# A change to a kernel

A Trainium2 kernel in raw Bass. Each change is traced through the code before it is run; then its result is given, and at the end why.

## The inputs

From the reference program:

~~~python
D_MODEL = 1024
BATCH = 1
SEQ = 256
DEPTH = 2
GRID_W = 64
NA_HEADS = 8
NA_HEAD_DIM = 64
NA_WIDTH = NA_HEADS * NA_HEAD_DIM
NA_KH_MAX = 8
NA_KW = 16
FN_GROUPS = 8
FN_GROUP_DIM = 64
FN_WIDTH = FN_GROUPS * FN_GROUP_DIM
LRU_BLOCKS = 8
LRU_BLOCK_DIM = 64
LRU_WIDTH = LRU_BLOCKS * LRU_BLOCK_DIM
LRU_C = 8.0
CONV_W = 4
CONV_PAD_LEFT = 2
N_BRANCH = 3
BRANCH_WIDTH = 512
SPLITS = [NA_WIDTH, 2 * NA_WIDTH, 3 * NA_WIDTH, 3 * NA_WIDTH + FN_WIDTH,
          3 * NA_WIDTH + FN_WIDTH + LRU_WIDTH, 3 * NA_WIDTH + FN_WIDTH + 2 * LRU_WIDTH]
IN_COLS = 3 * NA_WIDTH + FN_WIDTH + 2 * LRU_WIDTH + N_BRANCH * D_MODEL
D_FF = 3 * D_MODEL
N_EXPERTS = 8
TOP_K = 2
D_FF_EXPERT = D_FF // TOP_K
N_DENSE = (DEPTH + 1) // 2
N_MOE = DEPTH // 2
RMS_EPS = 1e-6
kernel_name = 'hybrid_na_fnet_rglru_moe_encoder'
_drawn_inputs = setup_inputs
def setup_inputs(seed: int = 0) -> dict:
    key = jax.random.key(seed)
    ks = jax.random.split(key, 24)
    f32 = jnp.float32
    def nrm(kk, shape, scale):
        return jax.random.normal(kk, shape, f32) * scale
    a_c = jax.random.uniform(ks[11], (DEPTH, 2, LRU_WIDTH), f32, 0.9, 0.999)
    a_base = a_c ** (1.0 / LRU_C)
    lru_lambda = jnp.log(a_base) - jnp.log1p(-a_base)
    return {
        'x': nrm(ks[0], (BATCH, SEQ, D_MODEL), 1.0),
        'norm_mix_g': 1.0 + nrm(ks[1], (DEPTH, D_MODEL), 0.02),
        'w_in': nrm(ks[2], (DEPTH, D_MODEL, IN_COLS), D_MODEL ** -0.5),
        'b_in': nrm(ks[3], (DEPTH, IN_COLS), 0.02),
        'na_rpb': nrm(ks[4], (DEPTH, NA_HEADS, 2 * NA_KH_MAX - 1, 2 * NA_KW - 1), 0.02),
        'conv_w': nrm(ks[5], (DEPTH, CONV_W, LRU_WIDTH), CONV_W ** -0.5),
        'conv_b': nrm(ks[6], (DEPTH, LRU_WIDTH), 0.02),
        'lru_wa': nrm(ks[7], (DEPTH, 2, LRU_BLOCKS, LRU_BLOCK_DIM, LRU_BLOCK_DIM), LRU_BLOCK_DIM ** -0.5),
        'lru_ba': nrm(ks[8], (DEPTH, 2, LRU_WIDTH), 0.02),
        'lru_wx': nrm(ks[9], (DEPTH, 2, LRU_BLOCKS, LRU_BLOCK_DIM, LRU_BLOCK_DIM), LRU_BLOCK_DIM ** -0.5),
        'lru_bx': nrm(ks[10], (DEPTH, 2, LRU_WIDTH), 0.02),
        'lru_lambda': lru_lambda,
        'w_branch': nrm(ks[12], (DEPTH, N_BRANCH, BRANCH_WIDTH, D_MODEL), BRANCH_WIDTH ** -0.5),
        'w_out': nrm(ks[13], (DEPTH, D_MODEL, D_MODEL), D_MODEL ** -0.5),
        'norm_ffn_g': 1.0 + nrm(ks[14], (DEPTH, D_MODEL), 0.02),
        'ffn_w_gu': nrm(ks[15], (N_DENSE, D_MODEL, 2 * D_FF), D_MODEL ** -0.5),
        'ffn_w_down': nrm(ks[16], (N_DENSE, D_FF, D_MODEL), D_FF ** -0.5),
        'router_w': nrm(ks[17], (N_MOE, D_MODEL, N_EXPERTS), D_MODEL ** -0.5),
        'moe_w_gu': nrm(ks[18], (N_MOE, N_EXPERTS, D_MODEL, 2 * D_FF_EXPERT), D_MODEL ** -0.5),
        'moe_w_down': nrm(ks[19], (N_MOE, N_EXPERTS, D_FF_EXPERT, D_MODEL), D_FF_EXPERT ** -0.5),
        'final_g': 1.0 + nrm(ks[20], (D_MODEL,), 0.02),
    }
def setup_inputs(seed=0):
    import zlib
    import numpy as np
    out = dict(_drawn_inputs(seed))
    spreads = {}
    factors = {'na_rpb': 14.599, 'lru_ba': 26.001, 'lru_bx': 7.631, 'final_g': 8.692}
    for name, (base, spread) in spreads.items():
        noise = np.random.default_rng([zlib.crc32(name.encode()), seed]).standard_normal(out[name].shape)
        drawn = base * np.exp(spread * noise) if base else spread * noise
        out[name] = __import__('jax').numpy.asarray(drawn.astype(out[name].dtype))
    for name, factor in factors.items():
        out[name] = (out[name] * factor).astype(out[name].dtype)
    return out
~~~

## The kernel

This version passes the check below. Parts that the changes do not touch are left out, as marked.

~~~python
import math
from contextlib import ExitStack
import numpy as np
import concourse.bass as bass
from concourse import mybir
F32 = mybir.dt.float32
F32R = mybir.dt.float32r
U32 = mybir.dt.uint32
I32 = mybir.dt.int32
ALU = mybir.AluOpType
ACT = mybir.ActivationFunctionType
AX_X = mybir.AxisListType.X
GELU_C = math.sqrt(2 / math.pi)
P = 128
SEQ, D = 256, 1024
TT = SEQ // P
KC = D // P
# ... lines 18 to 22 left out
BC = BR // P
IN_COLS = 3 * BR + BR + 2 * BR + 3 * D
D_FF = 3 * D
E, FE = 8, D_FF // 2
# ... lines 27 to 32 left out
RAW_MOE = 18
RH = 4
AHEAD = RH - 1
# ... lines 36 to 42 left out
U_MIX = U_IN + U_BR + U_OUT
FF_STEPS = D_FF // 512
U_FF = 12 * FF_STEPS
# ... lines 46 to 48 left out
BASE_FF = U_MIX
BASE_MOE = 2 * U_MIX + U_FF
AT_F1, AT_F2, AT_LF, AT_LB, AT_GELU, AT_ATT = 8, 12, 16, 25, 34, 28
# ... lines 52 to 59 stand in the diff
    i = np.arange(P)
    c[:, C_ID:C_ID + P] = np.eye(P)
    c[:, C_TRI:C_TRI + P] = i[:, None] < i[None, :]
    c[:, C_ONE:C_ONE + P] = 1.0
    c[:, C_IOTA:C_IOTA + P] = i
# ... lines 65 to 72 left out
    c[:, C_MASK:C_MASK + GRID_W] = np.where(inside, 0.0, NEG)
    s = np.arange(P + 1)
    for t in range(TT):
        a = 2 * np.pi * (((t * P + i)[:, None] * s[None, :]) % SEQ) / SEQ
        at = C_DFT + t * SEQ
# ... lines 78 to 83 stand in the diff
          moe_w_down, final_g, consts, out):
    with ExitStack() as ctx:
        def sb(name, shape, dt=F32):
            return ctx.enter_context(nc.sbuf_tensor(name, shape, dt))
        def sem(name):
            return ctx.enter_context(nc.semaphore(name))
        raw = sb("raw", [P, RAW, UNIT])
# ... lines 91 to 99 left out
        hn = gflat[:, 0:TT * D].rearrange("p (t d) -> p t d", t=TT)
        junk = gflat[:, TT * D:2 * TT * D].rearrange("p (t d) -> p t d", t=TT)
        rows_in = gflat[:, 5 * D:5 * D + 2 * P].rearrange("p (a b) -> p a b", a=2)
        xrow = gflat[:, 2 * D:3 * D]
        xt_full = gflat[:, 4 * D:6 * D]
        xt_3d = xt_full.rearrange("p (c s) -> p c s", c=KC)
# ... lines 106 to 118 left out
        p_t = sb("p_t", [P, 2, 2, SEQ])
        pt_t = sb("pt_t", [P, 2, SEQ])
        cst = sb("cst", [P, C_COLS])
        col = sb("col", [P, 192])
        col2 = sb("col2", [P, 120])
        small = sb("small", [P, 200])
        wlru = sb("wlru", [P, 2, 2, BC, HD])
        rw = sb("rw", [P, KC, E])
        g_t = sb("g_t", [P, 3, FIRST_SLOTS], F32R)
        g_lhs = [g_t[:, t:t + 2, :].rearrange("p a s -> p (a s)") for t in range(TT)]
        gc_t = sb("gc_t", [P, TT, FIRST_SLOTS])
        gw_t = sb("gw_t", [P, TT, FIRST_SLOTS])
# ... lines 131 to 136 stand in the diff
        cflat = conv_t[:, :, :].rearrange("p c s -> p (c s)")
        ident = cst[:, C_ID:C_ID + P]
        tri = cst[:, C_TRI:C_TRI + P]
        ones = cst[:, C_ONE:C_ONE + P]
# ... lines 141 to 152 left out
        logit = small[:, 16:32].rearrange("p (t e) -> p t e", t=TT)
        top8 = small[:, 32:48].rearrange("p (t e) -> p t e", t=TT)
        oh1 = small[:, 48:64].rearrange("p (t e) -> p t e", t=TT)
        oh2 = small[:, 64:80].rearrange("p (t e) -> p t e", t=TT)
        mask = small[:, 80:104].rearrange("p (t e) -> p t e", t=TT)
        comb = small[:, 104:128].rearrange("p (t e) -> p t e", t=TT)
        pos = small[:, 128:152].rearrange("p (t e) -> p t e", t=TT)
        wtop = small[:, 152:168].rearrange("p (t e) -> p t e", t=TT)
        cnt = small[:, 168:176]
        cmax = small[:, 176:177]
        slot_w = small[:, 177:178]
        idxf = small[:, 180:184].rearrange("p (t e) -> p t e", t=TT)
# ... lines 165 to 168 left out
        yhf = yh[:, :, :].rearrange("p c s -> p (c s)")
        ylf = yl[:, :, :].rearrange("p c s -> p (c s)")
        xhf = xh[:, :, :].rearrange("p c s -> p (c s)")
        xlf = xl[:, :, :].rearrange("p c s -> p (c s)")
        raw_full = [sem(f"raw_full{i}") for i in range(RAW)]
        mix_full = [sem(f"mix_full{i}") for i in range(RAW_MOE - RAW)]
        hi_done, lo_done, unit_used = sem("hi_done"), sem("lo_done"), sem("unit_used")
        ident_in, const_in, vec_in, rw_in = sem("ident_in"), sem("const_in"), sem("vec_in"), sem("rw_in")
        x_in = [sem(f"x_in{t}") for t in range(TT)]
        bias_in = [sem(f"bias_in{hp}") for hp in range(HEADS // 2)]
        wlru_in, row_in = sem("wlru_in"), sem("row_in")
        vec_t, col_ok, lam_act, col2_ok, zeroed = sem("vec_t"), sem("col_ok"), sem("lam_act"), sem("col2_ok"), sem("zeroed")
        eps_ok, bias_ok = sem("eps_ok"), sem("bias_ok")
        h_ready, squares, rms_ok, normed = sem("h_ready"), sem("squares"), sem("rms_ok"), sem("normed")
        xt_ps, xh_ok, xl_ok, acc_first = sem("xt_ps"), sem("xh_ok"), sem("xl_ok"), sem("acc_first")
        evac_a, evac_d = sem("evac_a"), sem("evac_d")
        f1_ps, ut_a, ut_d, f2_ps, yb_full, yb_h, yb_l = sem("f1_ps"), sem("ut_a"), sem("ut_d"), sem("f2_ps"), sem("yb_full"), sem("yb_h"), sem("yb_l")
        conv_ok, lru_ps, lru_tanh, lru_dec, mult_in, mult_ok, scanned = (
            sem("conv_ok"), sem("lru_ps"), sem("lru_tanh"), sem("lru_dec"), sem("mult_in"), sem("mult_ok"), sem("scanned"))
        gelu_in, gelu_t, yc_ok, yc_h, yc_l = sem("gelu_in"), sem("gelu_t"), sem("yc_ok"), sem("yc_h"), sem("yc_l")
        s_ps, s_max, p_exp, p_norm, pt_ps, pt_ok, av_ps, ya_h, ya_l = (
            sem("s_ps"), sem("s_max"), sem("p_exp"), sem("p_norm"), sem("pt_ps"), sem("pt_ok"), sem("av_ps"), sem("ya_h"), sem("ya_l"))
# ... lines 191 to 200 stand in the diff
        out_ok, stored = sem("out_ok"), sem("stored")
        dve_link, act_link = sem("dve_link"), sem("act_link")
        ACT_EVACS = [g not in (UF, V) for g in GROUPS] + [False] * len(BRANCHES)
# ... lines 204 to 212 left out
        def place(u):
            if u < BASE_MOE:
                return raw[:, u % RAW, :], raw_full[u % RAW], 16 * (u // RAW + 1)
            turn, j = (u - BASE_MOE) // RAW_MOE, (u - BASE_MOE) % RAW_MOE
# ... lines 217 to 221 left out
        def _(sp):
# ... lines 223 to 247 left out
            def load_vectors():
# ... lines 249 to 257 left out
                sp.dma_start(cst[:, P:], consts[:, P:]).then_inc(const_in, 16)
                sp.dma_start(rw[:, :, :], router_w[0].rearrange("(c p) e -> p c e", p=P)).then_inc(rw_in, 16)
            def mixer(l):
# ... lines 261 to 263 left out
                k = 0
                for g in GROUPS:
                    for r in range(4):
# ... lines 267 to 273 stand in the diff
                        load(BASE_MIX[l], k, square(w_branch[l, b], r, dg))
                        k += 1
                for r in range(U_OUT):
# ... lines 277 to 295 left out
            def experts(p):
                base = BASE_MOE + p * E * U_EX
                if p == 0:
                    sp.wait_ge(lo_done, BASE_MOE)
# ... lines 300 to 313 left out
            sp.dma_start(cst[:, 0:P], consts[:, 0:P]).then_inc(ident_in, 16)
# ... lines 315 to 320 left out
            sp.wait_ge(cnt_ok, 1)
# ... lines 322 to 324 left out
            for t in range(TT):
                sp.wait_ge(out_ok, t + 1)
                sp.dma_start(out[0, t * P:(t + 1) * P, :], hn[:, t, :]).then_inc(stored, 16)
            sp.wait_ge(stored, 16 * TT)
        @block.gpsimd
        def _(pool):
            def load_row(src, offset, read=None, count=0):
                if read is not None:
                    pool.wait_ge(read, count)
                pool.dma_start(row[:, :], bass.AP(src.tensor, offset, [[0, P], [1, D]])).then_inc(row_in, 16)
            def mask_tables(l, hp):
# ... lines 336 to 339 left out
                pool.tensor_tensor(bias_t[:, n * hp:n * hp + n, :], bias_t[:, n * hp:n * hp + n, :], m,
                                   ALU.add).then_inc(bias_ok, 1)
            def mixer(l):
# ... lines 343 to 345 left out
                load_row(norm_ffn_g, l * D, evac_d, evacs(DVE_EVACS, l, GROUPS.index(V)))
# ... lines 347 to 349 left out
            load_row(norm_mix_g, D, normed, 2 * TT * 2)
            mixer(1)
            load_row(final_g, 0, normed, 2 * TT * 4)
# ... lines 353 to 358 stand in the diff
            def link(ins):
                links[0] += 1
                ins.then_inc(act_link, 1)
                act.wait_ge(act_link, links[0])
            def hi(base, k, i=0, per=0):
                u = base + k
                ring = RAW_MOE if u >= BASE_MOE else RAW
                src, arrived, count = place(u)
                act.wait_ge(arrived, 16 * (per // ring) * i + count)
                if u >= RH:
                    act.wait_ge(unit_used, i * per + (u - RH + 1))
                act.activation(w_hi[:, u % RH, :], src, ACT.Copy).then_inc(hi_done, 1)
# ... lines 371 to 374 left out
            def norm(n, t):
                if n == 0:
                    act.wait_ge(x_in[t], 16)
                else:
                    act.wait_ge(h_ready, TT * (n - 1) + t + 1)
                act.activation(junk[:, t, :], h[:, t, :], ACT.Square, accum_out=ss[:, t:t + 1]).then_inc(squares, 1)
                act.wait_ge(squares, TT * n + t + 1)
                act.activation(rms[:, t:t + 1], ss[:, t:t + 1], ACT.Sqrt, scale=1.0 / D,
                               bias=eps_t[:, 0:1]).then_inc(rms_ok, 1)
            def norm_hi(n, t, b):
                act.wait_ge(xt_ps, 4 * n + 2 * t + b + 1)
# ... lines 386 to 559 left out
            def experts(p):
# ... lines 561 to 565 left out
                def weighted_g(e):
                    act.wait_ge(g_ok, e + ((E + 1) * p + 1))
# ... lines 568 to 571 left out
                    ins.then_inc(gw_ok, 1)
                def gather_rows(n, e):
                    act.wait_ge(gr_ps, e * 2 + (2 * n + 1))
                    act.activation(xrow[:, 0:512], ps[:, 6, :], ACT.Copy).then_inc(xr_a, 1)
                def gather_hi(n, e):
                    for b in range(2):
                        act.wait_ge(gth_ps, e * 2 + (2 * n + b + 1))
                        act.activation(xg_h[:, 512 * b:512 * b + 512], ps[:, 6 + b, :], ACT.Copy).then_inc(xgh_ok, 1)
                def rows_hi(n, e):
                    act.wait_ge(unit_used, e * U_EX + (B + (E * U_EX if n % (E + 1) == 0 else 0)))
                    for b in range(2):
                        ins = act.activation(ys_h[:, 512 * b:512 * b + 512], ps[:, 4 + b, :], ACT.Copy,
                                             scale=slot_w)
                        ins.then_inc(ysh_ok, 1)
                def product_hi(e, s):
                    act.wait_ge(at_ps, e * FE_STEPS + at_count(p, s))
                    o = 2048 + 512 * (s % 2)
                    act.activation(yhf[:, o:o + 512], ps[:, 2 * (s % 2), :], ACT.Copy).then_inc(ah_ok, 1)
                if p == 0:
# ... lines 591 to 604 stand in the diff
                    for k in range(AHEAD):
# ... lines 606 to 612 stand in the diff
                def turn(e, last):
                    rows_hi((E + 1) * p + 1, e)
                    for k in range(AHEAD, U_EX + AHEAD):
                        if k < U_EX or not last:
                            hi(B, k, e, U_EX)
                        if k == 4 + AHEAD:
                            silu(e, 0)
                        if k == 11 + AHEAD:
                            product_hi(e, 0)
                        if k == 7 + AHEAD:
                            weighted_g(e)
                        if k == 12 + AHEAD:
                            silu(e, 1)
                        if k == 16 + AHEAD:
                            act.wait_ge(gt_ps, e + (E * p + 1))
                            act.activation(gt_t[:, :], ps[:, 6, 0:P], ACT.Copy).then_inc(gt_ok, 1)
                            act.activation(weighted, ps[:, 6, P:2 * P], ACT.Copy, accum_out=slot_w).then_inc(gt_ok, 1)
                        if k == 20 + AHEAD:
# ... lines 631 to 638 stand in the diff
                            product_hi(e, 2)
                with act.Fori(0, E - 1) as e:
                    turn(e, False)
                turn(E - 1, True)
# ... lines 643 to 647 left out
            act.wait_ge(cnt_ok, 1)
# ... lines 649 to 655 left out
        def _(dve):
            links = [0]
            most = []
            def link(ins):
                links[0] += 1
                ins.then_inc(dve_link, 1)
                dve.wait_ge(dve_link, links[0])
            def lo(base, k, i=0, per=0):
                u = base + k
                dve.wait_ge(hi_done, i * per + (u + 1))
                dve.tensor_tensor(w_lo[:, u % RH, :], place(u)[0],
                                  w_hi[:, u % RH, :].bitcast(F32), ALU.subtract).then_inc(lo_done, 1)
            def norm(n, t):
                dve.wait_ge(rms_ok, TT * n + t + 1)
                link(dve.reciprocal(rinv[:, t:t + 1], rms[:, t:t + 1]))
                if t == 0:
                    dve.wait_ge(row_in, 16 * ({0: 0, 1: 2, 2: 3, 3: 5, 4: 6}[n] + 1))
                for half in range(2):
                    q = slice(512 * half, 512 * half + 512)
                    ins = dve.scalar_tensor_tensor(out=hn[:, t, q], in0=h[:, t, q], scalar=rinv[:, t:t + 1],
                                                   in1=row[:, q], op0=ALU.mult, op1=ALU.mult)
                    if n < 4:
                        ins.then_inc(normed, 1)
                if n == 4:
                    ins.then_inc(out_ok, 1)
            def norm_lo(n, t, b):
                dve.wait_ge(xh_ok, 4 * n + 2 * t + b + 1)
                at = (slice(None), slice(4 * b, 4 * b + 4), slice(P * t, P * t + P))
                dve.tensor_tensor(xl[at], ps[:, 4 + 2 * t + b, :].rearrange("p (c s) -> p c s", c=4),
                                  xh[at].bitcast(F32), ALU.subtract).then_inc(xl_ok, 1)
            def add_acc(n, end, t):
                if t == 0:
                    dve.wait_ge(acc_first, n)
                else:
                    dve.wait_ge(unit_used, end)
                for half in range(2):
                    ins = dve.tensor_tensor(h[:, t, 512 * half:512 * half + 512], ps[:, 4 + 2 * t + half, :],
                                            h[:, t, 512 * half:512 * half + 512], ALU.add)
                ins.then_inc(h_ready, 1)
            def enter(n, B):
                add_acc(n, B, 0)
# ... lines 697 to 705 stand in the diff
                for b in range(2):
                    norm_lo(n, 1, b)
            def set_up_columns():
# ... lines 709 to 718 left out
                dve.tensor_scalar(lam_w[:, 5, :], col[:, O_LAM:O_LAM + 16], -1.0, 0.0, ALU.mult, ALU.max).then_inc(col_ok, 1)
            def set_up_decay():
# ... lines 721 to 734 left out
                dve.tensor_scalar(col2[:, O_NSP:O_NSP + 16], lam_w[:, 4, :], -4.0, None, ALU.mult).then_inc(col2_ok, 1)
            def mixer(l):
# ... lines 737 to 750 left out
                for k in range(U_MIX):
# ... lines 752 to 806 left out
                    if k == AT_F2:
# ... lines 808 to 814 left out
                        half = lru[:, 2, :].rearrange("p (m s) -> p m s", m=BC)
# ... lines 816 to 925 left out
                    for dg in range(2):
                        if k == U_IN + 6 * (dg + 1) + 1:
                            for b in range(2):
                                dve.wait_ge(mh_ok, 4 * l + 2 * dg + b + 1)
                                at = 1024 * dg + 512 * b
                                dve.scalar_tensor_tensor(out=xlf[:, at:at + 512], in0=gflat[:, at:at + 512], scalar=0.5,
                                                         in1=xhf[:, at:at + 512].bitcast(F32), op0=ALU.mult,
                                                         op1=ALU.subtract).then_inc(ml_ok, 1)
                    if RH <= k + AHEAD < U_MIX:
                        lo(B, k + AHEAD)
            def product(n, b_u, u_end, i=0, per=0, units=0):
# ... lines 937 to 939 left out
                for b in range(2):
                    dve.wait_ge(silu_ok, 2 * i * per + (2 * n - 1 + b))
                    dve.tensor_tensor(prod_t[:, 512 * b:512 * b + 512], ps[:, b_u + b, :],
                                      silu_t[:, 512 * b:512 * b + 512], ALU.mult).then_inc(prod_ok, 1)
            def step_lo(n, i=0, per=0, at=0):
                for b in range(2):
                    dst = slice(at + 512 * b, at + 512 * b + 512)
                    dve.wait_ge(ah_ok, 2 * i * per + (2 * n - 1 + b))
                    dve.tensor_tensor(ylf[:, dst], prod_t[:, 512 * b:512 * b + 512], yhf[:, dst].bitcast(F32),
                                      ALU.subtract).then_inc(al_ok, 1)
            def turned_lo():
                for t in range(TT):
                    at = (slice(None), slice(0, 4), slice(P * t, P * t + P))
                    dve.wait_ge(ah_ok, t + 1)
                    dve.tensor_tensor(yl[at], ps[:, 4 + t, :].rearrange("p (c s) -> p c s", c=4), yh[at].bitcast(F32),
                                      ALU.subtract).then_inc(al_ok, 1)
# ... lines 956 to 978 left out
            def build_g(p, e):
                for t in range(TT):
                    o = C_IOTA + FIRST_SLOTS * p
                    ins = dve.tensor_scalar(g_t[:, 2 * t, :], cst[:, o:o + FIRST_SLOTS],
                                            pos[:, t, bass.ds(e, 1)], mask[:, t, bass.ds(e, 1)],
                                            ALU.is_equal, ALU.mult)
                ins.then_inc(g_ok, 1)
            def experts(p):
                B = BASE_MOE + p * E * U_EX
                def product_rows(s, e):
# ... lines 989 to 993 left out
                    dve.tensor_tensor(prod_t[:, 0:512], ps[:, 2 * (s % 2) + 1, :], silu_t[:, 0:512],
                                      ALU.mult).then_inc(prod_ok, 1)
                def product_lo(s, e):
                    dve.wait_ge(ah_ok, e * FE_STEPS + ff_count(p, 0, s))
# ... lines 998 to 1003 stand in the diff
                def gather_lo(n, e):
                    for b in range(2):
                        dve.wait_ge(xgh_ok, e * 2 + (2 * n + b + 1))
                        dve.tensor_tensor(xg_l[:, 512 * b:512 * b + 512], ps[:, 6 + b, :],
                                          xg_h[:, 512 * b:512 * b + 512].bitcast(F32), ALU.subtract).then_inc(xgl_ok, 1)
                def rows_lo(n, e):
                    for b in range(2):
                        dve.wait_ge(ysh_ok, e * 2 + (2 * (n - 1) + b + 1))
                        dve.scalar_tensor_tensor(out=ys_l[:, 512 * b:512 * b + 512], in0=ps[:, 4 + b, :], scalar=slot_w,
                                                 in1=ys_h[:, 512 * b:512 * b + 512].bitcast(F32), op0=ALU.mult,
                                                 op1=ALU.subtract).then_inc(ysl_ok, 1)
                def scatter_add(n, e, qs=range(4)):
                    for q in qs:
                        half, t = q // 2, q % 2
                        dve.wait_ge(sc_ps, e * 4 + (4 * (n - 1) + q + 1))
# ... lines 1019 to 1045 stand in the diff
                        if k == 31:
                            product_rows(2, e)
                        if k < U_EX or not last:
                            lo(B, k, e, U_EX)
                        if last and p == 0 and k == 5:
                            most.append(dve.value_load(cnt_i[0:1, 0:1], min_val=0, max_val=SEQ))
                        if k == 11:
                            product_rows(0, e)
                        if k in (12, 13):
# ... lines 1055 to 1068 stand in the diff
                            product_lo(2, e)
                with dve.Fori(0, E - 1) as e:
                    turn(e, False)
                turn(E - 1, True)
# ... lines 1073 to 1102 stand in the diff
                for t in range(TT):
                    i = dve.tensor_scalar(comb[:, t, 0:E], oh1[:, t, :], wtop[:, t, 4:5], None, ALU.mult)
                link(i)
                for t in range(TT):
                    i = dve.scalar_tensor_tensor(out=comb[:, t, 0:E], in0=oh2[:, t, :], scalar=wtop[:, t, 5:6],
# ... lines 1108 to 1114 stand in the diff
            mixer(0)
            dense()
            mixer(1)
            experts(0)
            with dve.If(most[0] > FIRST_SLOTS):
                experts(1)
            dve.memset(cmax, 0.0).then_inc(h_ready, TT)
# ... lines 1122 to 1124 left out
        def _(pe):
            mm = pe.matmul
# ... lines 1127 to 1189 left out
            def keep_warm(n):
                for _ in range(n):
                    pe.transpose(ps[:, 2, 0:P], ident, ident)
            def turn(n, t, b):
                pe.wait_ge(normed, 2 * (TT * n + t) + b + 1)
                for c in range(4):
                    ins = pe.transpose(ps[:, 4 + 2 * t + b, P * c:P * c + P], hn[:, t, P * (4 * b + c):P * (4 * b + c) + P], ident)
                ins.then_inc(xt_ps, 1)
            def first_tokens(n, base, bank):
# ... lines 1199 to 1210 stand in the diff
            def mixer(l):
                B = BASE_MIX[l]
                if l == 0:
                    keep_warm(8)
                    for b in range(2):
                        turn(0, 0, b)
# ... lines 1217 to 1220 left out
                for k in range(4, U_MIX - 4):
                    if l == 0 and k == 4:
# ... lines 1223 to 1225 left out
                        pe.transpose(ps[:, 5, 0:n], rows_in[0:n, 1, :], ident[0:n, 0:n]).then_inc(vec_t, 1)
# ... lines 1227 to 1325 left out
            def dense():
# ... lines 1327 to 1352 left out
                down(B + 16, 1, True)
                with pe.Fori(0, FF_STEPS - 2) as i:
# ... lines 1355 to 1360 stand in the diff
                    for t in range(TT):
                        o = D * t + 512 * half
# ... lines 1363 to 1373 stand in the diff
                        ins.then_inc(gth_ps, 1)
            def scatter(n, e):
                pe.wait_ge(ysl_ok, e * 2 + 2 * n)
                for half in range(2):
                    for ys, last in ((ys_h, False), (ys_l, True)):
                        for t in range(TT):
                            q = slice(FIRST_SLOTS * t, FIRST_SLOTS * t + FIRST_SLOTS)
                            ins = mm(ps[:, (6, 7, 4, 5)[2 * half + t], :], gt_t[q, :], ys[q, 512 * half:512 * half + 512],
# ... lines 1382 to 1423 stand in the diff
                            pe.wait_ge(prod_ok, e * FE_STEPS + (ff_count(p, 0, 0) - 1))
                        if s == 0 and k in (0, 2):
                            pe.wait_ge(xgl_ok, e * 2 + (2 * n0 + 1 + k // 2))
                        if s == 2 and k == 0:
                            pe.wait_ge(prod_ok, e * FE_STEPS + ff_count(p, 0, 0))
                        wh, wl = split(B, k0 + k, e, U_EX)
                        for kk in range(2):
                            c = 2 * (k % 4) + kk
                            ins = mm3(ps[:, 2 * (s % 2) + k // 4, :], xg_h[:, P * c:P * c + P], xg_l[:, P * c:P * c + P],
                                      wh[:, 512 * kk:512 * kk + 512], wl[:, 512 * kk:512 * kk + 512],
                                      first=(c == 0), last=(c == KC - 1))
# ... lines 1435 to 1440 left out
                def down(k0, s, e, ks=range(4)):
                    pe.wait_ge(al_ok, e * FE_STEPS + ff_count(p, 0, s))
                    if s == 0:
                        pe.wait_ge(ysl_ok, e * 2 + 2 * (n0 + 1))
# ... lines 1445 to 1448 left out
                with pe.Fori(0, E) as e:
                    gate_up(0, 0, e)
                    scatter(n0 + 1, e)
                    gate_up(8, 1, e, range(3))
                    turn_product(0, e)
                    gate_up(8, 1, e, range(3, 8))
                    pe.wait_ge(sc_add, e * 4 + 4 * (n0 + 1))
# ... lines 1456 to 1468 stand in the diff
                    down(32, 2, e)
                scatter(n0 + E + 1, 0)
# ... lines 1471 to 1476 left out
            pe.wait_ge(cnt_ok, 1)
# ... lines 1478 to 1501 left out
~~~

## The check

Each version is built for the chip and then run in the instruction-level simulator with its race detector on. The run must end, and the outputs must be finite and agree with the reference within bounds. A version can fail by a data race, a semaphore race, a deadlock, NaN or inf, wrong values, a read of memory that it has not written, or a refusal by the build. The simulator fills memory that was never written with NaN and refuses most reads of bytes that still belong to an earlier tile.

## Change 1, to the kernel above

~~~diff
--- before.py
+++ after.py
@@ -52,8 +52,8 @@
 AT_CONV = 9
 UNITS_ATT = [(hp, t) for hp in range(HEADS // 2) for t in range(TT)]
 NA = len(UNITS_ATT)
-C_ID, C_TRI, C_ONE, C_IOTA, C_CC, C_MASK, C_DFT, C_I8 = 0, 128, 256, 384, 640, 896, 960, 1472
-C_COLS = 1480
+C_ID, C_TRI, C_ONE, C_IOTA, C_CC, C_MASK, C_DFT, C_I8, C_TOK = 0, 128, 256, 384, 640, 896, 960, 1472, 1480
+C_COLS = 1484
 FIRST_SLOTS = P // TT
 def constants():
     c = np.zeros((P, C_COLS), np.float32)
@@ -78,6 +78,8 @@
         c[:, at:at + P + 1] = np.cos(a) / math.sqrt(SEQ * HD)
         c[:, at + P + 1:at + SEQ] = np.sin(a)[:, 1:P] / math.sqrt(SEQ * HD)
     c[:, C_I8:C_I8 + 8] = np.arange(8)
+    for t in range(TT):
+        c[:, C_TOK + 2 * t:C_TOK + 2 * t + 2] = (t * P + i)[:, None]
     return c
 def build(nc, x, norm_mix_g, w_in, b_in, rpb, conv_w, conv_b, lru_wa, lru_ba, lru_wx, lru_bx,
           lru_lambda, w_branch, w_out, norm_ffn_g, ffn_w_gu, ffn_w_down, router_w, moe_w_gu,
@@ -131,6 +133,9 @@
         gt_t = sb("gt_t", [P, P], F32R)
         idx = sb("idx", [P, TT, 8], U32)
         cnt_i = sb("cnt_i", [P, 2], I32)
+        token_id = sb("token_id", [P, TT, 2], F32R)
+        slot_row = sb("slot_row", [P, 1], U32)
+        hn_rows = nc.dram_tensor("hn_rows", (SEQ, D), F32, kind="Internal").ap()
         eps_t = sb("eps_t", [P, 1])
         ps = ctx.enter_context(nc.psum_tensor("ps", [P, 8, 512], F32))
         ux_in = ux_t[:, :, 2:2 + SEQ]
@@ -191,10 +196,11 @@
         merged, mh_ok, ml_ok = sem("merged"), sem("mh_ok"), sem("ml_ok")
         ft_ps = sem("ft_ps")
         silu_ok, prod_ok, ah_ok, al_ok, at_ps = sem("silu_ok"), sem("prod_ok"), sem("ah_ok"), sem("al_ok"), sem("at_ps")
-        hnh_ok, hnl_dve, hnl_pool, xt_a, xt_d, lg_ps, lg_row, lg_t, lg_d, w2_ok, mask_ok, comb_ok, pos_ps, cnt_ps, cnt_ok = (
-            sem("hnh_ok"), sem("hnl_dve"), sem("hnl_pool"), sem("xt_a"), sem("xt_d"), sem("lg_ps"), sem("lg_row"), sem("lg_t"), sem("lg_d"), sem("w2_ok"), sem("mask_ok"), sem("comb_ok"), sem("pos_ps"),
+        hnh_ok, hnl_dve, hnl_pool, xt_a, xt_d, lg_ps, g_first, lg_d, w2_ok, mask_ok, comb_ok, pos_ps, cnt_ps, cnt_ok = (
+            sem("hnh_ok"), sem("hnl_dve"), sem("hnl_pool"), sem("xt_a"), sem("xt_d"), sem("lg_ps"), sem("g_first"), sem("lg_d"), sem("w2_ok"), sem("mask_ok"), sem("comb_ok"), sem("pos_ps"),
             sem("cnt_ps"), sem("cnt_ok"))
         gw_ok = sem("gw_ok")
+        rows_out, token_ok, row_ps, row_ok, xr_in = sem("rows_out"), sem("token_ok"), sem("row_ps"), sem("row_ok"), sem("xr_in")
         g_ok, gr_ps, xr_a, xr_d, gth_ps, xgh_ok, xgl_ok, gt_ps, gt_ok, slot_zero, ysh_ok, ysl_ok, sc_ps, sc_add = (
             sem("g_ok"), sem("gr_ps"), sem("xr_a"), sem("xr_d"), sem("gth_ps"), sem("xgh_ok"), sem("xgl_ok"), sem("gt_ps"), sem("gt_ok"), sem("slot_zero"),
             sem("ysh_ok"), sem("ysl_ok"), sem("sc_ps"), sem("sc_add"))
@@ -267,7 +273,7 @@
                         load(BASE_MIX[l], k, square(w_in[l], r, g))
                         load_tables(l, k - 4)
                         k += 1
-                        if l == 0 and k == 3:
+                        if l == 0 and k == 5:
                             load_vectors()
                 for dg, b in BRANCHES:
                     for r in range(2):
@@ -353,6 +359,14 @@
             pool.wait_ge(hnh_ok, 1)
             pool.tensor_tensor(ylf[:, 0:D], gflat[:, 0:D], yhf[:, 0:D].bitcast(F32),
                                ALU.subtract).then_inc(hnl_pool, 1)
+            for t in range(TT):
+                pool.wait_ge(normed, 2 * (TT * 3 + t + 1))
+                pool.dma_start(hn_rows[P * t:P * t + P, :], hn[:, t, :]).then_inc(rows_out, 16)
+            pool.wait_ge(rows_out, 16 * TT)
+            for e in range(E):
+                pool.wait_ge(row_ok, e + 1)
+                pool.wait_ge(gth_ps, 2 * e + 2)
+                pool.indirect_dma_start(xrow, None, hn_rows, bass.IndirectOffsetOnAxis(slot_row[:, 0:1], 0)).then_inc(xr_in, 16)
         @block.scalar
         def _(act):
             links = [0]
@@ -591,14 +605,17 @@
                     norm_table(3)
                     for t in range(TT):
                         norm(3, t)
+                        if t == 1:
+                            hi(B, 1)
                         act.wait_ge(xt_ps, 4 * 3 + 2 * t + 1)
                         act.activation(xt_3d[:, 0:4, P * t:P * t + P], ps[:, 4 + 2 * t, :].rearrange("p (c s) -> p c s", c=4),
                                        ACT.Copy).then_inc(xt_a, 1)
                         act.wait_ge(normed, 2 * (TT * 3 + t + 1))
                         act.activation(yhf[:, D * t:D * t + D], gflat[:, D * t:D * t + D], ACT.Copy).then_inc(hnh_ok, 1)
+                        if t == 0:
+                            hi(B, 0)
                     link(act.activation(table_in, eps_t[:, 0:1], ACT.Exp))
-                    for k in range(AHEAD):
-                        hi(B, k)
+                    hi(B, 2)
                     act.wait_ge(lg_d, 1)
                     act.activation(wtop[:, :, 2:3], wtop[:, :, 1:2], ACT.Exp).then_inc(w2_ok, 1)
                 else:
@@ -606,7 +623,7 @@
                         hi(B, k)
                 if p == 0:
                     link(act.activation(table_in, eps_t[:, 0:1], ACT.Silu))
-                gather_rows((E + 1) * p, 0)
+                gather_rows(p, 0)
                 gather_hi((E + 1) * p, 0)
                 act.wait_ge(slot_zero, p + 1)
                 act.wait_ge(comb_ok, 1)
@@ -631,8 +648,8 @@
                             product_hi(e, 1)
                         if k == 24 + AHEAD:
                             silu(e, 2)
-                        if k == 25 + AHEAD:
-                            gather_rows((E + 1) * p + 1, e)
+                        if p and k == 25 + AHEAD:
+                            gather_rows(p + 1, e)
                         if k == 28 + AHEAD:
                             gather_hi((E + 1) * p + 1, e)
                         if k == 30 + AHEAD:
@@ -697,9 +714,9 @@
                 norm(n, 0)
                 lo(B, 0)
                 norm_lo(n, 0, 0)
+                add_acc(n, B, 1)
                 lo(B, 1)
                 norm_lo(n, 0, 1)
-                add_acc(n, B, 1)
                 lo(B, 2)
                 norm(n, 1)
                 lo(B, 3)
@@ -998,6 +1015,9 @@
                     o = 2048 + 512 * (s % 2)
                     dve.tensor_tensor(ylf[:, o:o + 512], ps[:, 2 * (s % 2), :], yhf[:, o:o + 512].bitcast(F32),
                                       ALU.subtract).then_inc(al_ok, 1)
+                def rows_of_slots(e):
+                    dve.wait_ge(row_ps, e + 1)
+                    dve.tensor_copy(slot_row[:, :], ps[:, 7, 0:1]).then_inc(row_ok, 1)
                 def gather_rows(n, e):
                     dve.wait_ge(gr_ps, e * 2 + (2 * n + 2))
                     dve.tensor_copy(xrow[:, 512:1024], ps[:, 7, :]).then_inc(xr_d, 1)
@@ -1019,27 +1039,38 @@
                         dve.tensor_tensor(h[:, t, 512 * half:512 * half + 512], ps[:, (6, 7, 4, 5)[q], :],
                                           h[:, t, 512 * half:512 * half + 512], ALU.add).then_inc(sc_add, 1)
                 if p == 0:
-                    for t in range(TT):
-                        add_acc(3, BASE_MOE, t)
-                        norm(3, t)
-                        dve.wait_ge(xt_ps, 4 * 3 + 2 * t + 2)
-                        dve.tensor_copy(xt_3d[:, 4:8, P * t:P * t + P], ps[:, 5 + 2 * t, :].rearrange("p (c s) -> p c s", c=4))\
-                            .then_inc(xt_d, 1)
+                    dve.memset(small[:, 80:152], 0.0)
                     dve.memset(g_t[:, :, :].bitcast(F32), 0.0)
+                    dve.tensor_copy(token_id[:, :, :], cst[:, C_TOK:C_TOK + 2 * TT].rearrange("p (t a) -> p t a", t=TT))\
+                        .then_inc(token_ok, 1)
                     link(dve.memset(gt_t[:, :].bitcast(F32), 0.0))
+                    add_acc(3, BASE_MOE, 0)
+                    norm(3, 0)
+                    rows_turned(0)
+                    add_acc(3, BASE_MOE, 1)
+                    lo(B, 0)
+                    norm(3, 1)
+                    top_two(0)
+                    rows_turned(1)
+                    slot_table(0)
                     dve.wait_ge(hnh_ok, 2)
                     dve.tensor_tensor(ylf[:, D:2 * D], gflat[:, D:2 * D], yhf[:, D:2 * D].bitcast(F32),
                                       ALU.subtract).then_inc(hnl_dve, 1)
-                    lo(B, 0)
-                    route()
-                build_g(p, 0)
+                    top_two(1)
+                    dve.tensor_tensor(wtop[:, :, 1:2], top8[:, :, 1:2], top8[:, :, 0:1], ALU.subtract).then_inc(lg_d, 1)
+                    slot_table(1)
+                    lo(B, 1)
+                    lo(B, 2)
+                else:
+                    build_g(p, 0)
+                dve.memset(slot_w, 0.0).then_inc(slot_zero, 1)
+                if p:
+                    for k in range(AHEAD):
+                        lo(B, k)
+                gather_rows(p, 0)
+                gather_lo((E + 1) * p, 0)
                 if p == 0:
                     route_weights()
-                dve.memset(slot_w, 0.0).then_inc(slot_zero, 1)
-                for k in range(1 if p == 0 else 0, AHEAD):
-                    lo(B, k)
-                gather_rows((E + 1) * p, 0)
-                gather_lo((E + 1) * p, 0)
                 def turn(e, last):
                     rows_lo((E + 1) * p + 1, e)
                     for k in range(AHEAD, U_EX + AHEAD):
@@ -1055,14 +1086,16 @@
                             scatter_add((E + 1) * p + 1, e, (range(0, 2), range(2, 4))[k - 12])
                         if k == 14:
                             product_lo(0, e)
+                            dve.wait_ge(gw_ok, e + (E * p + 1))
+                            build_g(p, e + 1)
                         if k == 19:
                             product_rows(1, e)
+                        if p == 0 and k == 20:
+                            rows_of_slots(e)
                         if k == 23:
-                            dve.wait_ge(gt_ps, e + (E * p + 1))
-                            build_g(p, e + 1)
                             product_lo(1, e)
-                        if k == 28:
-                            gather_rows((E + 1) * p + 1, e)
+                        if p and k == 28:
+                            gather_rows(p + 1, e)
                         if k == 31:
                             gather_lo((E + 1) * p + 1, e)
                         if k == 33:
@@ -1073,30 +1106,28 @@
                 rows_lo((E + 1) * (p + 1), 0)
                 scatter_add((E + 1) * (p + 1), 0)
                 dve.wait_ge(sc_add, 4 * (E + 1) * (p + 1))
-            def route():
-                link(dve.memset(small[:, 80:152], 0.0))
-                dve.wait_ge(lg_ps, 1)
-                dve.tensor_copy(p_t[0:E, 0, 0, :], ps[0:E, 0, 0:SEQ]).then_inc(lg_row, 1)
-                dve.wait_ge(lg_t, 1)
-                link(dve.tensor_copy(logit, ps[:, 1, 0:TT * E].rearrange("p (t e) -> p t e", t=TT)))
-                for t in range(TT):
-                    i = dve.max(top8[:, t, :], logit[:, t, :])
-                link(i)
-                for t in range(TT):
-                    i = dve.max_index(idx[:, t, :], top8[:, t, :], logit[:, t, :])
-                link(i)
-                link(dve.tensor_copy(idxf[:, :, 0:2], idx[:, :, 0:2]))
-                for t in range(TT):
-                    for j, oh in enumerate((oh1, oh2)):
-                        i = dve.tensor_scalar(oh[:, t, :], cst[:, C_I8:C_I8 + E], idxf[:, t, j:j + 1], None,
-                                              ALU.is_equal)
-                link(i)
-                dve.tensor_tensor(mask[:, :, 0:E], oh1, oh2, ALU.add).then_inc(mask_ok, 1)
-                dve.tensor_tensor(wtop[:, :, 1:2], top8[:, :, 1:2], top8[:, :, 0:1], ALU.subtract).then_inc(lg_d, 1)
-                dve.wait_ge(pos_ps, 1)
-                link(dve.tensor_copy(pos[:, :, 0:E], ps[:, 1, 64:64 + TT * E].rearrange("p (t e) -> p t e", t=TT)))
+            def rows_turned(t):
+                dve.wait_ge(xt_ps, 4 * 3 + 2 * t + 2)
+                dve.tensor_copy(xt_3d[:, 4:8, P * t:P * t + P], ps[:, 5 + 2 * t, :].rearrange("p (c s) -> p c s", c=4))\
+                    .then_inc(xt_d, 1)
+            def top_two(t):
+                number = cst[:, C_I8:C_I8 + E]
+                dve.wait_ge(lg_ps, t + 1)
+                link(dve.tensor_copy(logit[:, t, :], ps[:, t, 0:E]))
+                link(dve.max(top8[:, t, :], logit[:, t, :]))
+                link(dve.max_index(idx[:, t, :], top8[:, t, :], logit[:, t, :]))
+                link(dve.tensor_copy(idxf[:, t, 0:2], idx[:, t, 0:2]))
+                link(dve.tensor_scalar(oh2[:, t, :], number, idxf[:, t, 1:2], None, ALU.is_equal))
+                dve.scalar_tensor_tensor(out=mask[:, t, 0:E], in0=number, scalar=idxf[:, t, 0:1], in1=oh2[:, t, :],
+                                         op0=ALU.is_equal, op1=ALU.add).then_inc(mask_ok, 1)
+            def slot_table(t):
+                dve.wait_ge(pos_ps, t + 1)
+                link(dve.tensor_copy(pos[:, t, 0:E], ps[:, 3, E * t:E * t + E]))
+                dve.tensor_scalar(g_t[:, 2 * t, :], cst[:, C_IOTA:C_IOTA + FIRST_SLOTS], pos[:, t, 0:1], mask[:, t, 0:1],
+                                  ALU.is_equal, ALU.mult).then_inc(g_ok if t else g_first, 1)
             def route_weights():
                 dve.wait_ge(w2_ok, 1)
+                dve.tensor_tensor(oh1, mask[:, :, 0:E], oh2, ALU.subtract)
                 link(dve.tensor_scalar(wtop[:, :, 3:4], wtop[:, :, 2:3], 1.0, None, ALU.add))
                 link(dve.reciprocal(wtop[:, :, 4:5], wtop[:, :, 3:4]))
                 link(dve.tensor_tensor(wtop[:, :, 5:6], wtop[:, :, 4:5], wtop[:, :, 2:3], ALU.mult))
@@ -1108,7 +1139,7 @@
                                                  in1=comb[:, t, 0:E], op0=ALU.mult, op1=ALU.add)
                 i.then_inc(comb_ok, 1)
                 dve.wait_ge(cnt_ps, 1)
-                link(dve.tensor_reduce(cmax, ps[:, 3, 0:TT * E], AX_X, ALU.max))
+                link(dve.tensor_reduce(cmax, ps[:, 0, 64:64 + TT * E], AX_X, ALU.max))
                 dve.tensor_copy(cnt_i[:, 0:1], cmax).then_inc(cnt_ok, 1)
                 dve.wait_ge(cnt_ok, 1)
             dve.memset(eps_t[:, :], EPS).then_inc(eps_ok, 1)
@@ -1199,12 +1230,9 @@
                 for r in range(4):
                     pe.wait_ge(xl_ok, 4 * n + r // 2 + 1)
                     unit_tokens_tile(base, r, r, bank, 0)
-                    if n == 0 and r == 1:
+                    if r == (2 if n else 1):
                         for b in range(2):
                             turn(n, 1, b)
-                if n:
-                    for b in range(2):
-                        turn(n, 1, b)
                 for r in range(4):
                     pe.wait_ge(xl_ok, 4 * n + 2 + r // 2 + 1)
                     unit_tokens_tile(base, r, r, bank + 1, 1)
@@ -1355,6 +1383,11 @@
                     gate_up(B + 20, 3, i, 12)
                     down(B + 28, 2, False, i, 12)
                 last_wide(B, U_FF - 4, yh[:, BC:2 * BC, :], yl[:, BC:2 * BC, :], 2, (al_ok, 2 * FF_STEPS - 1))
+            def rows_of_slots(e):
+                pe.wait_ge(g_ok, e + 2)
+                for t in range(TT):
+                    ins = mm(ps[:, 7, 0:2], g_lhs[t], token_id[:, t, :], start=(t == 0), stop=(t == TT - 1))
+                ins.then_inc(row_ps, 1)
             def gather(n, e):
                 pe.wait_ge(g_ok, e + n)
                 for half in range(2):
@@ -1363,11 +1396,13 @@
                         mm(ps[:, 6 + half, :], g_lhs[t], yhf[:, o:o + 512], start=(t == 0), stop=False)
                         ins = mm(ps[:, 6 + half, :], g_lhs[t], ylf[:, o:o + 512], start=False, stop=(t == TT - 1))
                     ins.then_inc(gr_ps, 1)
-            def turn_rows(n, e):
+            def turn_rows(n, e, fetched):
+                if fetched:
+                    pe.wait_ge(xr_in, e * 16 + 16)
                 for c in range(KC):
-                    if c == 0:
+                    if not fetched and c == 0:
                         pe.wait_ge(xr_a, e + n)
-                    if c == KC // 2:
+                    if not fetched and c == KC // 2:
                         pe.wait_ge(xr_d, e + n)
                     ins = pe.transpose(ps[:, 6 + c // 4, P * (c % 4):P * (c % 4) + P], xrow[:, P * c:P * c + P], ident)
                     if c % 4 == 3:
@@ -1382,42 +1417,51 @@
                                      start=not last, stop=last)
                             if last:
                                 ins.then_inc(sc_ps, 1)
+            def logits(t):
+                pe.wait_ge(xt_a, t + 1)
+                pe.wait_ge(xt_d, t + 1)
+                for c in range(KC):
+                    ins = mm(ps[:, t, 0:E], xt_3d[:, c, P * t:P * t + P], rw[:, c, :], start=(c == 0), stop=(c == KC - 1))
+                ins.then_inc(lg_ps, 1)
+            def positions(t):
+                pe.wait_ge(mask_ok, t + 1)
+                mm(ps[:, 3, E * t:E * t + E], tri, mask[:, t, 0:E], start=True, stop=True).then_inc(pos_ps, 1)
+            def first_rows(t):
+                for half in range(2):
+                    o = D * t + 512 * half
+                    mm(ps[:, 6 + half, :], g_lhs[t], yhf[:, o:o + 512], start=(t == 0), stop=False)
+                    ins = mm(ps[:, 6 + half, :], g_lhs[t], ylf[:, o:o + 512], start=False, stop=(t == TT - 1))
+                    if t == TT - 1:
+                        ins.then_inc(gr_ps, 1)
             def route():
                 pe.wait_ge(rw_in, 16)
+                keep_warm(6)
+                logits(0)
+                keep_warm(8)
                 for b in range(2):
                     turn(3, 1, b)
-                for c in range(KC):
-                    if c % (KC // 2) == 0:
-                        pe.wait_ge(xt_a if c < KC // 2 else xt_d, TT)
-                    ins = mm(ps[0:E, 0, 0:SEQ], rw[:, c, :], xt_full[:, SEQ * c:SEQ * c + SEQ],
-                             start=(c == 0), stop=(c == KC - 1))
-                ins.then_inc(lg_ps, 1)
-                keep_warm(4)
-                pe.wait_ge(lg_row, 1)
+                positions(0)
+                logits(1)
+                pe.wait_ge(g_first, 1)
+                pe.wait_ge(hnl_pool, 1)
+                first_rows(0)
+                keep_warm(3)
+                positions(1)
                 for t in range(TT):
-                    ins = pe.transpose(ps[:, 1, E * t:E * t + E], p_t[0:E, 0, 0, P * t:P * t + P], ident[0:E, 0:E])
-                ins.then_inc(lg_t, 1)
-                keep_warm(16)
-                pe.wait_ge(mask_ok, 1)
-                mm(ps[:, 1, 64:64 + E], tri, mask[:, 0, 0:E], start=True, stop=True)
-                mm(ps[:, 1, 64 + E:64 + 2 * E], tri, mask[:, 1, 0:E], start=True, stop=True).then_inc(pos_ps, 1)
-                mm(ps[:, 3, 0:E], ones, mask[:, 0, 0:E], start=True, stop=True)
-                mm(ps[:, 3, E:2 * E], ones, mask[:, 1, 0:E], start=True, stop=True).then_inc(cnt_ps, 1)
+                    ins = mm(ps[:, 0, 64 + E * t:64 + E * t + E], ones, mask[:, t, 0:E], start=True, stop=True)
+                ins.then_inc(cnt_ps, 1)
+                pe.wait_ge(g_ok, 1)
+                pe.wait_ge(hnl_dve, 1)
+                first_rows(1)
+                keep_warm(3)
             def experts(p):
                 B = BASE_MOE + p * E * U_EX
                 n0 = (E + 1) * p
-                if p == 0:
-                    pe.wait_ge(hnl_dve, 1)
-                    pe.wait_ge(hnl_pool, 1)
-                    keep_warm(5)
-                gather(n0 + 1, 0)
-                if p == 0:
-                    keep_warm(3)
-                turn_rows(n0 + 1, 0)
+                if p:
+                    gather(n0 + 1, 0)
+                turn_rows(p + 1, 0, False)
                 if p == 0:
                     keep_warm(6)
-                pe.wait_ge(comb_ok, 1)
-                pe.wait_ge(cnt_ok, 1)
                 def gate_up(k0, s, e, ks=range(8)):
                     for k in ks:
                         if s == 0 and k == 0:
@@ -1456,13 +1500,17 @@
                     pe.wait_ge(gw_ok, e + (E * p + 1))
                     pe.transpose(ps[:, 6, 0:P], gc_t[:, :, :].rearrange("p t s -> p (t s)"), ident)
                     pe.transpose(ps[:, 6, P:2 * P], gw_t[:, :, :].rearrange("p t s -> p (t s)"), ident).then_inc(gt_ps, 1)
+                    if p == 0:
+                        pe.wait_ge(token_ok, 1)
+                        rows_of_slots(e)
                     down(16, 0, e)
                     turn_product(1, e)
                     gate_up(20, 2, e, range(5))
                     pe.wait_ge(gt_ok, e * 2 + 2 * (E * p + 1))
-                    gather(n0 + 2, e)
+                    if p:
+                        gather(n0 + 2, e)
                     gate_up(20, 2, e, range(5, 8))
-                    turn_rows(n0 + 2, e)
+                    turn_rows(p + 2, e, p == 0)
                     down(28, 1, e, range(2))
                     turn_product(2, e)
                     down(28, 1, e, range(2, 4))
~~~

### Trace

1. Hunks in order.
- Constants: adds `C_TOK` at 1480 and widens `C_COLS` to 1484; token numbers go into columns 1480..1483.
- Buffers: `token_id` (F32R, [128,2,2]), `slot_row` (U32, [128,1]), DRAM `hn_rows` [256,1024].
- Semaphores: drops `lg_row`, `lg_t`; adds `g_first`, `rows_out`, `token_ok`, `row_ps`, `row_ok`, `xr_in`.
- SP: `load_vectors` goes after five loads.
- Pool: stores `hn` to `hn_rows`, then eight indirect gathers into `xrow`.
- ACT: `hi(B, 0..2)` spread through the norm; `gather_rows` in the turn only for p = 1.
- DVE `enter`: `add_acc(n, B, 1)` moves up.
- DVE experts: `rows_of_slots`, per-tile routing, `build_g` at k = 14, `route_weights` after `gather_lo`; the count is read from bank 0.
- PE: `turn(n, 1, b)` at r = 2; `rows_of_slots`, `logits`, `positions`, `first_rows`; the `comb_ok` and `cnt_ok` waits before `gate_up` go.

2. Constants. `cst[:, P:]` is loaded whole, so columns 1480..1483 arrive with `const_in`. `token_id` is copied from `C_TOK` and announced by `token_ok`, for which PE waits. Values stop at 255. Written before read.

3. Pool's store. `normed` reaches 2*(6+t+1) = 14 and 16 after norm 3 of each tile, the values waited for. Each store then reads a finished `hn[:, t, :]`, and `wait_ge(rows_out, 32)` is the full total of two DMAs, as the Trainium skill's DMA page requires before a dependent DMA. Whether other expert tensors lie over `gflat[:, 0:2*D]` is in left-out lines.

4. Can Pool's order block PE? `load_row(final_g, 0, normed, 16)` precedes the `hnl_pool` subtract, and PE waits `hnl_pool` before `first_rows(0)`. `normed` 16 needs `norm(3, 1)` on DVE, which follows `add_acc(3, BASE_MOE, 1)` and `lo(B, 0)`; the latter needs ACT's `hi(B, 0)`, issued after the t = 0 copies. None of these needs `first_rows`. No cycle.

5. Indirect gathers. At e = 0 Pool waits `row_ok` 1 and `gth_ps` 2, the end of the first `turn_rows`, so the old `xrow` has been read. At e = 7 it waits `gth_ps` 16, reached after the turns of e = 0..6. PE waits `xr_in` 16*(e+1), with one DMA in flight. Could DVE overwrite `slot_row` in turn e+1 too soon? `gather_lo` of turn e waits `xgh_ok`, which follows `gth_ps`, which follows `xr_in`; ordered. At e = 7, `build_g(p, 8)` reads the zeroed column 8 (width 12), so all indices are 0. Empty slots fetch token 0 with zero weight instead of zeros.

6. `build_g` at k = 14 in place of 23. Readers of `g_t` are `weighted_g` (closed by the `gw_ok` wait), `first_rows` (closed by DVE's earlier `gr_ps` wait) and PE's `rows_of_slots` of turn e-1 (closed by `dve.wait_ge(row_ps, e + 1)` at k = 20). `g_ok` is 1 after `slot_table(1)`, 9 after eight builds, and 10 after p = 1's first, which matches `gather(n0 + 1, 0)`. For p = 1, `gr_ps` goes 2 to 4 and n = 1 needs 4; `xr_a` goes 1 to 2 and `turn_rows(2, 0, False)` needs 2. Counts agree.

7. Bank 7 in `rows_of_slots`. The scatter's bank 7 is released by `pe.wait_ge(sc_add, e * 4 + 4 * (n0 + 1))`. DVE's read of `ps[:, 7, 0:1]` precedes `row_ok`, hence `xr_in`, hence the next bank 7 write in `turn_rows`. Bank 6 is freed by `gt_ok`. Ordered.

8. Routing banks. `logits(t)` writes bank t, `positions(t)` bank 3, `keep_warm` bank 2. `positions(1)` waits `mask_ok` 2, which DVE raises after `slot_table(0)` has read bank 3. `first_rows(0)` overwrites banks 6 and 7: bank 6's copy is covered by `xt_a` 2 in `logits(1)`, bank 7's by `g_first`, issued after `rows_turned(1)`. The count matmuls write `ps[:, 0, 64:80]` after `mask_ok` 2, so DVE's read of the first logits in bank 0 is over. These close.

9. Who reads the counts, and when may bank 0 be rewritten? The reader is now `dve.tensor_reduce(cmax, ps[:, 0, 64:64 + TT * E], ...)` in `route_weights`. DVE's order for p = 0 is `lo(B, 1)`, `lo(B, 2)`, the `slot_w` memset, `gather_rows(p, 0)`, `gather_lo`, and only then `route_weights()`. Inside that function the reduce follows a chain of linked instructions on `wtop` and `comb`.

10. The next writer of bank 0 is PE's `gate_up(0, 0, e)` at e = 0: `ps[:, 2 * (s % 2) + k // 4, :]` with s = 0, k = 0 is bank 0, all 512 columns, `first` true at c = 0. Its waits are:
- `prod_ok` at `ff_count(p, 0, 0) - 1`. For s = 2 the code waits `ff_count(p, 0, 0)` for this expert's first product, so one less is the count before that product, reached earlier.
- `xgl_ok` at 2*0 + 1 + 0 = 1, raised by the first half of `gather_lo`, before `route_weights`.
- `split(B, 0, ...)`, whose body is left out; unit 0's `lo` is also before `route_weights`.

11. Is there another order? Before `gate_up`, PE runs `turn_rows(1, 0, False)`, which waits `xr_a` 1 and `xr_d` 1; `xr_d` comes from DVE's `gather_rows`, again before the reduce. `keep_warm(6)` waits for nothing. Of the two removed lines, `pe.wait_ge(comb_ok, 1)` and `pe.wait_ge(cnt_ok, 1)`, the second would have held PE until the counts were read. The remaining PE wait on `cnt_ok` comes after the p = 0 expert loop. A wait needing `lo` of unit 3, which sits in DVE's turn after `route_weights`, arises only at k = 3; k = 0, 1, 2 already write bank 0.

12. So PE can write bank 0 once `xgl_ok` is 1, while DVE still has the second half of `gather_lo` and the linked chain before its read of the same columns. The bytes overlap (0..511 against 64..79) with no path from the reduce to the matmul. The Trainium skill's PSUM page requires bank-and-quadrant separation or a semaphore between two engines; neither exists. If the matmul lands first, `cmax` holds gate products instead of counts, which also corrupts the `most[0] > FIRST_SLOTS` test.

13. Remaining places. In `enter`, `add_acc(n, B, 1)` waits `unit_used` B, and PE's `turn(n, 1, b)` at r = 2 needs units 0..2 and `normed`, all issued by DVE before `lo(B, 3)`; no cycle shows. `oh1` as mask minus `oh2` is followed by links before its use. `load_vectors` after five loads stands ahead of PE's use at k = 4 only by its own semaphore; nothing cyclic is printed.

14. Ranking. The one fault that follows from printed lines is the unordered pair on PSUM bank 0: the count reduce on DVE against expert 0's first gate matmul on PE. The missing edge exists on every schedule, and it is met at the start of the p = 0 experts, before wrong counts could matter. The forecast is a data race.

Verdict before the run: it fails with a data race (chance of passing: 5 in 100).

### Result

The version failed with a data race.

~~~text
PsumBankConflict: PSUM bank conflict (core 0): DVE READ(ps) and the earlier PE WRITE(ps) both use PSUM bank 0, partitions 0-31, and nothing orders them: the earlier instruction is PE instruction #4648 and engine DVE is only synchronized with PE instructions through #4624.
Prior Instruction I-9448 :  PE Matmult out=[dt.float32@ps_set:[[4096, 128], [1, 512]]] in=[dt.float32r@w_hi_set+2560:[[4096, 128], [1, 512]], dt.float32r@xl_set+640:[[2048, 128], [1, 128]]] start_tensor_calc=False stop_tensor_calc=False tile_size=(128, 128) tile_position=(0, 0)  update:S[unit_used]++1
Current Instruction I-4205 : DVE TensorReduce wait:S[cnt_ps]>=1 out=[dt.float32@small_set+176:[[200, 128], [1, 1]]] in=[dt.float32@ps_set+64:[[4096, 128], [1, 16]]] op=AluOpType.max axis=AxisListType.X  update:S[dve_link]++1
~~~

## Trying a fix

Step 12 found it. DVE's `TensorReduce` waits only for `cnt_ps` and reads columns 64..79 of `ps` bank 0, while PE #4648, expert 0's gate `Matmult` on `w_hi`, writes all 512; DVE is synchronized only through #4624. PE needs `cnt_ok`, raised after the reduce, before that write.

~~~diff
--- before.py
+++ after.py
@@ -1463,4 +1463,5 @@
                 if p == 0:
                     keep_warm(6)
+                    pe.wait_ge(cnt_ok, 1)
                 def gate_up(k0, s, e, ks=range(8)):
                     for k in ks:
~~~

`cnt_ok` rises on an instruction linked behind the reduce, so every gate matmul follows the read of bank 0. No cycle shows: `route_weights` needs `xgh_ok`, `w2_ok` and `cnt_ps`, all raised without `gate_up`, and the turned rows are issued before the new wait. No semaphore total changes. The remaining risk is a second fault hidden behind this one, likely around the indirect fetches or overlays of `hn` and `xrow` in left-out lines. Chance of passing: 85 in 100.

The patched version passed the check.

The run confirms that one wait orders expert 0's gate product behind the reduce, in the simulator only, as the patched version was not run on a chip. It cures the fault: the wait stands before the first write of bank 0 that follows the count matmuls. It gives up the overlap of `route_weights` with the first gate matmuls. Running the reduce before `gather_rows` on DVE was open too. Not every hunk is proven alone.

## Why change 1 failed

The deciding rule is in the message and on the Trainium skill's PSUM page: two engines on one bank and quadrant must be ordered. Before the change, `route_weights` stood ahead of `gather_rows` and `gather_lo` on DVE, so PE's waits on `xr_d` and `xgl_ok`, like its wait on `cnt_ok`, were met only after the counts were read, and the counts lay in bank 3. A chip could be harmed: the first matmul can overwrite the counts, or collide with the read and raise `PSUM_COLLISION`.

The trace in hindsight. Steps 9 to 12 decided it. The operand at `xl_set+640` gives 640 = 5 * 128, so c = 5 and likely k = 2, which step 11 lists among the writes before unit 3's `lo` can hold PE.

Step 6's list of the readers of `g_t` is incomplete: for p = 1 PE's `gather` reads it too, and DVE's `gr_ps` waits in `gather_rows` order those reads before the next `build_g`.

Recounted: `normed` 14 and 16, `gth_ps` 2 + 7 * 2 = 16, `g_ok` 1 + 8 = 9, then 10, and `gr_ps` 4 all hold.

Step 10's reading of `ff_count` and `split`, and step 13's on `load_vectors`, rest on left-out lines. The pass of the patched version settles the doubts of steps 3 and 13 for the simulator only.

To carry over. When a change deletes a wait before a matmul loop, or moves a PSUM read on another engine later or to another bank, compare the read's bank and quadrants with those the loop writes, and look for a wait before the write on something raised after the read.
